# A change to a kernel

A Trainium2 kernel in Tile. Each change is traced through the code before it is run; then its result is given, and at the end why.

## The inputs

From the reference program:

~~~python
D_MODEL = 1024
BATCH = 1
SEQ = 1024
DEPTH = 1
DEC_BATCH = 1
DEC_SEQ = 64
PAST_LEN = 1024
CHUNK = 64
N_HEADS = 16
HEAD_DIM = 64
D_ATT = N_HEADS * HEAD_DIM
D_CONV = D_MODEL
CONV_W = 31
N_PAST_CHUNKS = 8
ATT_PAST = N_PAST_CHUNKS * CHUNK
REL_CLIP = 128
D_FF = 2816
FFN_W = 3
PLE_DIM = 256
N_IN = 2 * D_CONV + 3 * D_ATT + 2 * D_MODEL
SPLITS = [D_CONV, 2 * D_CONV, 2 * D_CONV + D_ATT, 2 * D_CONV + 2 * D_ATT, 2 * D_CONV + 3 * D_ATT]
EPS = 1e-6
NEG_INF = -1e30
kernel_name = "streaming_conformer_hybrid_step"
_first_inputs = setup_inputs
_narrow_inputs = setup_inputs
~~~

The reference program's inputs, by name, type and shape:

~~~text
x_prompt: float32 [1, 1024, 1024]
x_sample: float32 [1, 64, 1024]
p_prompt: float32 [1, 1, 1024, 256]
p_sample: float32 [1, 1, 64, 256]
cache_att_k: float32 [1, 1, 512, 16, 64]
cache_att_v: float32 [1, 1, 512, 16, 64]
state_conv: float32 [1, 1, 30, 1024]
state_ffn_conv: float32 [1, 1, 2, 2816]
norm_mix: float32 [1, 1024]
w_in: float32 [1, 1024, 7168]
conv_dw: float32 [1, 31, 1024]
conv_dw_b: float32 [1, 1024]
conv_ln_g: float32 [1, 1024]
conv_ln_b: float32 [1, 1024]
w_conv_out: float32 [1, 1024, 1024]
rel_table: float32 [1, 16, 257]
w_att_out: float32 [1, 1024, 1024]
b_gate: float32 [1, 2048]
w_out: float32 [1, 1024, 1024]
norm_ffn: float32 [1, 1024]
w_ffn_up: float32 [1, 1024, 5632]
ffn_dw: float32 [1, 3, 2816]
ffn_dw_b: float32 [1, 2816]
w_ffn_down: float32 [1, 2816, 1024]
norm_ple: float32 [1, 1024]
w_ple_gate: float32 [1, 1024, 1024]
w_ple_proj: float32 [1, 256, 1024]
norm_final: float32 [1024]
~~~

## The kernel

This version passes the check below. Parts that the changes do not touch are left out, as marked.

~~~python
from contextlib import ExitStack
import numpy as np
import concourse.bass as bass
import concourse.tile as tile
from concourse import mybir
from concourse._compat import with_exitstack
F32 = mybir.dt.float32
F32R = mybir.dt.float32r
AF = mybir.ActivationFunctionType
ALU = mybir.AluOpType
PSUM = bass.MemoryType.PSUM
DRAM = bass.MemoryType.DRAM
P = 128
D = 1024
KT = 8
SEQ = 1024
SMP = 64
T = SEQ + SMP
# ... lines 19 to 25 left out
GR = [(0, 384), (384, 384), (768, 320)]
CW_S = 2 * (CW - 1) + SEQ
UW = 1152
# ... lines 29 to 32 left out
KW = SEQ + PAST + SMP
RATIO = 0.46
ROWS = (0, 1, 2, 3)
HT = T // 2
GQ = [(272 * i, 272) for i in range(4)]
LAG = (1, 1, 4)
HDVE = {0: (1, 2, 3, 4), 1: (0, 1, 2, 4, 6), 2: (0, 2, 4, 6)}
WARM = 14
SUMS = {0: [(0, (0, 2, 4, 6)), (0, (1, 3, 5, 7))], 1: [(1, (0, 1, 2, 3, 4)), (0, (5, 6, 7))],
        2: [(1, (0, 1, 2, 3, 6)), (0, (4, 5, 7))]}
SQ = {-1: [(1, 0), (1, 1), (1, 2)], 0: [(1, 3)], 1: [(1, 4)], 2: [(1, 5), (1, 6)], 3: [(1, 7)], 6: [(2, 0)],
      7: [(2, 1)], 8: [(2, 2)], 9: [(2, 3), (2, 4)], 10: [(2, 5)], 11: [(2, 6), (2, 7)]}
ADD = {0: [(1, 1)], 1: [(1, 2)], 2: [(1, 3), (1, 4)], 3: [(1, 6)], 5: [(1, 7)], 8: [(2, 1), (2, 2)],
       10: [(2, 3)], 11: [(2, 5), (2, 6)], 12: [(2, 7)]}
# ... lines 47 to 54 stand in the diff
               ("b_gate", 16), ("norm_ffn", 8), ("ffn_dw", NF * 3), ("ffn_dw_b", NF), ("norm_ple", 8),
               ("norm_final", 8), ("state_conv", 8 * (CW - 1)), ("state_ffn", NF * 2)):
    PCOLS[_n] = _o
    _o += _c
NPAR = _o
@with_exitstack
def encoder_step(ctx: ExitStack, tc: tile.TileContext, I, O):
# ... lines 62 to 65 left out
    const = ctx.enter_context(tc.tile_pool(name="const", bufs=1))
    dram = ctx.enter_context(tc.tile_pool(name="dram", bufs=1, space=DRAM))
    wp = ctx.enter_context(tc.tile_pool(name="wp", bufs=2))
    xc = ctx.enter_context(tc.tile_pool(name="xc", bufs=8))
    ap_ = ctx.enter_context(tc.tile_pool(name="pa", bufs=8))
    ident = const.tile([P, P], F32, name="ident")
    cc = const.tile([P, NPAR + 4 * NF + 8], F32, name="cc")
    par = cc[:, 0:NPAR]
# ... lines 74 to 76 left out
    e_d = dram.tile([NH, 767], F32, name="e_d")
    f_d = [dram.tile([P, 767], F32, name="f_d") for _ in range(NH)]
    a_d = dram.tile([KT, P, 2, T], F32, name="a_d")
    s_d = dram.tile([16, P, T], F32, name="s_d")
    def pc(name, i):
        o = PCOLS[name] + i
        return par[:, o:o + 1]
    units = []
    w_in, w_up, w_down = I["w_in"], I["w_ffn_up"], I["w_ffn_down"]
# ... lines 86 to 88 left out
    def w_load():
        i = ws["loaded"]
        if i >= len(units):
            return
        src, k, _ = units[i]
        t = wp.tile([P, KT, P], F32, tag="raw", name="raw", bufs=2)
        dma_in(out=t[:, 0:k, :], in_=src)
        raws[i] = t
        ws["loaded"] += 1
    def w_split():
# ... lines 99 to 101 left out
        while ws["loaded"] <= i:
            w_load()
        _, k, big = units[i]
        raw = raws.pop(i)
        if big:
            pool, tag = (ap_, "pair") if big == "a" else (bp_[0], "pb")
            hl = pool.tile([P, 2, KT, P], F32R, tag=tag, name="wbig")
        else:
            hl = wp.tile([P, 2, KT, P], F32R, tag="whl", name="whl", bufs=2)
        nc.scalar.activation(out=hl[:, 0, 0:k, :], in_=raw[:, 0:k, :], func=AF.Copy)
        nc.vector.tensor_tensor(out=hl[:, 1, 0:k, :], in0=raw[:, 0:k, :], in1=hl[:, 0, 0:k, :].bitcast(F32),
                                op=ALU.subtract)
        hls[i] = hl
        ws["split"] += 1
    def w_use():
        i = ws["used"]
        while ws["split"] <= i:
            w_split()
        ws["used"] += 1
        return hls.pop(i)
    def w_ahead(n=1):
        while ws["split"] < min(ws["used"] + n, len(units)):
            w_split()
        while ws["loaded"] < min(ws["split"] + 2, len(units)):
            w_load()
    def mm3(ps, hl, rhs, c0, n, K=KT, hook=None, wsel=None):
        wsel = wsel or (lambda hl, s, k: hl[:, s, k, :])
        for k in range(K):
            r = rhs[k]
            nc.tensor.matmul(ps, lhsT=wsel(hl, 0, k), rhs=r[:, 0, c0:c0 + n], start=(k == 0), stop=False)
            nc.tensor.matmul(ps, lhsT=wsel(hl, 0, k), rhs=r[:, 1, c0:c0 + n], start=False, stop=False)
            nc.tensor.matmul(ps, lhsT=wsel(hl, 1, k), rhs=r[:, 0, c0:c0 + n], start=False, stop=(k == K - 1))
            if type(hook) is dict:
                if k in hook:
                    hook[k]()
            elif hook is not None and k == K // 2 - 1:
                hook()
    def split_into(dst, c0, n, src, scale=1.0):
        nc.scalar.activation(out=dst[:, 0, c0:c0 + n], in_=src, func=AF.Copy, scale=scale)
        nc.vector.scalar_tensor_tensor(out=dst[:, 1, c0:c0 + n], in0=src, scalar=scale,
                                       in1=dst[:, 0, c0:c0 + n].bitcast(F32), op0=ALU.mult, op1=ALU.subtract)
    misc = [None]
    def norm_parts(srcs, gain, R, n, dst, c0, tmp, on_dve=()):
        hn = {}
        def low(f, eng):
            eng.tensor_tensor(out=dst[f][:, 1, c0:c0 + n], in0=hn[f][:, 0:n],
                              in1=dst[f][:, 0, c0:c0 + n].bitcast(F32), op=ALU.subtract)
        for f in range(KT + 1):
            if f < KT:
# ... lines 151 to 153 left out
                nc.scalar.activation(out=dst[f][:, 0, c0:c0 + n], in_=hn[f][:, 0:n], func=AF.Copy)
# ... lines 155 to 158 left out
            yield
    def col_mean(acc_ap, n, name, add_eps, power):
        nt = (n + P - 1) // P
        ps = misc[0].tile([P, 512], F32, tag="m", name="st_ps")
        for t in range(nt):
            nc.tensor.matmul(ps[:, t:t + 1], lhsT=acc_ap[:, t * P:(t + 1) * P], rhs=ones, start=True, stop=True)
        nc.vector.tensor_scalar(out=sv[:, 0:nt], in0=ps[:, 0:nt], scalar1=EPS if add_eps else 0.0, scalar2=None,
                                op0=ALU.add)
# ... lines 167 to 170 left out
    def spread(col, n, ps=None):
        nt = (n + P - 1) // P
        if ps is None:
            ps = misc[0].tile([P, 512], F32, tag="m", name="sp_ps")
        for t in range(nt):
            nc.tensor.matmul(ps[:, t * P:(t + 1) * P], lhsT=col[:, t:t + 1].to_broadcast([P, P]), rhs=ident,
                             start=True, stop=True)
        return ps
    with tc.manual_schedule():
# ... lines 180 to 198 left out
        for f in range(8):
            units.append((I["w_conv_out"][f], KT, False))
        for f in range(8):
            units.append((I["w_att_out"][f], KT, False))
        for f in range(8):
            units.append((I["w_out"][f], KT, "a" if f >= 2 else False))
        chunks = [list(range(0, 7)), list(range(7, 13)), list(range(13, 18)), list(range(18, 22))]
        def late_units():
            for ch in chunks[:-1]:
                for f in range(8):
                    units.append((w_down[f][:, ch[0]:ch[-1] + 1, :], len(ch), False))
                    if ch is chunks[-2] and f in ROWS:
                        units.append((w_down[:, :, chunks[-1][ROWS.index(f)], :].rearrange("f p c -> p f c"), KT, "a"))
            for f in range(8):
# ... lines 213 to 226 stand in the diff
        at = att.enter_context(tc.tile_pool(name="att", bufs=1))
        pjp = att.enter_context(tc.tile_pool(name="pj", bufs=2, space=PSUM))
        ps_s = att.enter_context(tc.tile_pool(name="ps_s", bufs=1, space=PSUM))
        ps_t = att.enter_context(tc.tile_pool(name="ps_t", bufs=1, space=PSUM))
        ps_o = att.enter_context(tc.tile_pool(name="ps_o", bufs=1, space=PSUM))
# ... lines 232 to 237 stand in the diff
            return hsq[f % 2][:, f // 2 * 384:f // 2 * 384 + n]
        def head_small():
            rr = at.tile([NH, 257], F32, tag="sg", name="rr", bufs=2)
            dma_in(out=rr, in_=I["rel_rev"])
            et = at.tile([NH, 767], F32, tag="vst", name="et")
            nc.vector.tensor_scalar(out=et[:, 511:767], in0=rr[:, 0:256], scalar1=-1.0, scalar2=None, op0=ALU.mult)
            nc.vector.tensor_scalar(out=et[:, 0:511], in0=rr[:, 0:1].to_broadcast([NH, 511]), scalar1=-1.0,
# ... lines 245 to 261 left out
        def conv_jobs(f):
            def tap0():
                c_t[f] = xc.tile([P, CCOL], F32, tag="xc", name="c")
                u = u_t[f]
                nc.vector.tensor_scalar(out=c_t[f], in0=u[:, 0:CCOL], scalar1=pc("conv_dw", f * CW),
                                        scalar2=pc("conv_dw_b", f), op0=ALU.mult, op1=ALU.add)
            def tap(j):
                def go():
                    nc.vector.scalar_tensor_tensor(out=c_t[f], in0=u_t[f][:, j:j + CCOL],
                                                   scalar=pc("conv_dw", f * CW + j), in1=c_t[f],
                                                   op0=ALU.mult, op1=ALU.add)
# ... lines 273 to 283 left out
        def ln_add(f):
            def go():
                if f == 1:
                    st["acc"] = at.tile([P, UW], F32, tag="lnb", name="lacc")
                    nc.vector.memset(st["acc"][:, CCOL:UW], 0.0)
                a = c_t[0] if f == 1 else st["acc"][:, 0:CCOL]
                nc.vector.tensor_tensor(out=st["acc"][:, 0:CCOL], in0=a, in1=c_t[f], op=ALU.add)
            return go
        def ln_jobs():
            NT = (CCOL + P - 1) // P
            def mean(power):
                def go():
# ... lines 296 to 299 left out
                    st["v"] = at.tile([P, 12], F32, tag="lv", name="lv", bufs=3)
                    nc.vector.tensor_scalar(out=st["v"][:, 0:NT], in0=ps[:, 0:NT], scalar1=EPS if power else 0.0,
                                            scalar2=None, op0=ALU.add)
                    if power:
                        r = at.tile([P, 12], F32, tag="lv", name="lr", bufs=3)
                        h = at.tile([P, 12], F32, tag="lv", name="lh", bufs=3)
# ... lines 306 to 309 left out
            def spr(g):
                def go():
                    if g == 0:
                        st["B"] = at.tile([P, UW], F32, tag="lnb", name="lnb")
                    ps = misc[0].tile([P, 512], F32, tag="m", name="sp_ps")
                    for t in range(3):
                        nc.tensor.matmul(ps[:, t * P:(t + 1) * P],
                                         lhsT=st["v"][:, 3 * g + t:3 * g + t + 1].to_broadcast([P, P]), rhs=ident,
                                         start=True, stop=True)
                    nc.scalar.activation(out=st["B"][:, 384 * g:384 * g + 384], in_=ps[:, 0:384], func=AF.Copy)
                return go
            def center(f):
                return lambda: nc.vector.tensor_tensor(out=c_t[f], in0=c_t[f], in1=st["B"][:, 0:CCOL],
                                                       op=ALU.subtract)
            def square(f):
                def go():
                    if f == 0:
                        st["acc"] = xc.tile([P, UW], F32, tag="u", name="lacc2", bufs=2)
                        nc.vector.memset(st["acc"][:, CCOL:UW], 0.0)
                        st["sq"] = xc.tile([P, UW], F32, tag="u", name="lsq", bufs=2)
# ... lines 330 to 332 left out
            def add2(f):
                return lambda: nc.vector.tensor_tensor(out=st["acc"][:, 0:CCOL], in0=st["acc"][:, 0:CCOL],
                                                       in1=st["sq"][:, 0:CCOL], op=ALU.add)
            def scale(f):
                return lambda: nc.vector.tensor_tensor(out=c_t[f], in0=c_t[f], in1=st["B"][:, 0:CCOL], op=ALU.mult)
            def affine(f):
                return lambda: nc.scalar.activation(out=c_t[f], in_=c_t[f], func=AF.Identity,
                                                    scale=pc("conv_ln_g", f), bias=pc("conv_ln_b", f))
# ... lines 341 to 345 left out
            def silu(f):
                def go():
                    th = st["sq"] if f % 2 else st["acc"]
                    nc.vector.scalar_tensor_tensor(out=c_t[f], in0=th[:, 0:CCOL], scalar=1.0, in1=c_t[f],
                                                   op0=ALU.add, op1=ALU.mult)
# ... lines 351 to 382 left out
        ql = [at.tile([P, T], F32R, tag=f"QL{h}", name="QL") for h in range(2)]
# ... lines 384 to 407 left out
                nc.tensor.matmul(ps[0:m, x, 0:wm], lhsT=ql[h][:, q0:q0 + m], rhs=c["K"][h][:, a:a + wm],
                                 start=False, stop=True)
# ... lines 410 to 420 left out
        def step_T(st):
# ... lines 422 to 427 left out
            pt = at.tile([P, 640], F32, tag="pt", name="pt", bufs=2)
# ... lines 429 to 435 left out
        def step_PV(st):
            m, n, pt, h = st["m"], st["n"], st["pt"], st["h"]
# ... lines 438 to 499 left out
                b = at.tile([P, 640], F32, tag=f"bias{h}", name="bias")
# ... lines 501 to 506 left out
            kc_t[i] = at.tile([P, 576], F32, tag="vst", name="kc")
# ... lines 508 to 529 left out
        def job_begin(kind, i):
# ... lines 531 to 535 left out
            if kind == "k":
                if i < 7:
                    bias_rows(i + 1)
                cur[i]["K"] = [at.tile([P, KW], F32R, tag=f"K{h}", name="K") for h in range(2)]
# ... lines 540 to 549 left out
            ps_full = pjp.tile([P, 512], F32, tag="pj", name="pj")
# ... lines 551 to 553 left out
        def evac(kind, i, g, ps):
# ... lines 555 to 566 left out
                elif kind == "ga":
# ... lines 568 to 571 left out
                    if g == 2:
                        cst = at.tile([P, 2 * (CW - 1)], F32, tag="cst", name="cst")
                        nc.scalar.activation(out=cst[:, 0:30], in_=u[:, SEQ:SEQ + 30], func=AF.Copy, scale=0.5)
                        nc.scalar.activation(out=cst[:, 30:60], in_=u[:, CW_S + 64 - 30:CW_S + 64], func=AF.Copy,
# ... lines 576 to 578 left out
                elif kind == "s":
                    sg = at.tile([P, 384], F32, tag="sg", name="sg", bufs=2)
                    nc.scalar.activation(out=sg[:, 0:n], in_=ps, func=AF.Tanh, scale=0.5, bias=pc("b_gate", i))
                    dma_st(out=s_d[i][:, c0:c0 + n], in_=sg[:, 0:n])
                elif kind == "q":
                    c = cur[i]
                    for b in (0, 64):
                        for h in range(2):
                            a = 64 * h
                            o = a if b == 0 else 64 - a
                            nc.scalar.activation(out=c["Q"][h][o:o + 64, c0:c0 + n], in_=ps[a:a + 64], func=AF.Copy,
                                                 scale=-0.125)
                    for h in range(2):
                        a = 64 * h
                        q = c["Q"][h]
                        nc.vector.scalar_tensor_tensor(out=ql[h][a:a + 64, c0:c0 + n], in0=ps[a:a + 64],
                                                       scalar=-0.125, in1=q[a:a + 64, c0:c0 + n].bitcast(F32),
                                                       op0=ALU.mult, op1=ALU.subtract)
                elif kind == "k":
                    c = cur[i]
                    for h in range(2):
                        a = 64 * h
                        for o, w, d in segs(c0, n, 0, SEQ + PAST):
                            nc.scalar.activation(out=c["K"][h][a:a + 64, d:d + w], in_=ps[a:a + 64, o:o + w],
                                                 func=AF.Copy)
                    for h in range(2):
                        a, b = (0, 64) if h == 0 else (64, 0)
                        kt = c["K"][h]
                        for o, w, d in segs(c0, n, 0, SEQ + PAST):
                            nc.vector.tensor_tensor(out=kt[b:b + 64, d:d + w], in0=ps[a:a + 64, o:o + w],
                                                    in1=kt[a:a + 64, d:d + w].bitcast(F32), op=ALU.subtract)
                    if g == 1:
                        c["kst"] = at.tile([P, 576], F32, tag="vst", name="kst")
                        nc.scalar.activation(out=c["kst"][:, 0:256], in_=ps[:, 128:384], func=AF.Copy)
                    elif g == 2:
                        nc.scalar.activation(out=c["kst"][:, 256:576], in_=ps, func=AF.Copy)
                        dma_st(out=O["k_new"][i], in_=c["kst"])
                elif kind == "v":
                    c = cur[i]
                    if g == 0:
                        c["v"] = at.tile([P, 13, P], F32, tag="v", name="v")
                        c["vst"] = at.tile([P, T], F32, tag="vst", name="vst")
                        dma_in(out=c["v"][:, 8:12, :], in_=I["v_cache"][i])
                    nc.scalar.activation(out=c["vst"][:, c0:c0 + n], in_=ps, func=AF.Copy)
                    def vt(c=c, c0=c0, n=n, g=g):
                        tp = ps_m.tile([P, 512], F32, tag="m", name="v_ps")
                        nt = 3 if g < 2 else 2
                        for t in range(nt):
                            nc.tensor.transpose(tp[:, t * P:(t + 1) * P], c["vst"][:, c0 + t * P:c0 + (t + 1) * P], ident)
                        if g == 2:
                            nc.tensor.transpose(tp[0:64, 2 * P:3 * P], c["vst"][:, SEQ:T], ident)
                        b = c0 // P
                        nc.scalar.activation(out=c["v"][:, b:b + nt, :].rearrange("p t c -> p (t c)"),
                                             in_=tp[:, 0:nt * P], func=AF.Copy)
                        if g == 2:
                            nc.scalar.activation(out=c["v"][0:64, 12, :], in_=tp[0:64, 2 * P:3 * P], func=AF.Copy)
                            dma_st(out=O["v_new"][i], in_=c["vst"][:, 512:T])
# ... lines 636 to 640 left out
        wz = at.tile([P, 512], mybir.dt.bfloat16, tag="sg", name="wz", bufs=2)
        nc.vector.memset(wz, 0.0)
        def warm(n):
            ps = ps_s.tile([P, 2, 512], F32, tag="s", name="warm")
            for _ in range(n):
                nc.tensor.matmul(ps[:, 0, :], lhsT=wz[:, 0:P], rhs=wz, start=True, stop=True)
        stat, tot = {}, {}
        def head_acc(g, f):
            c0, n = GR[g]
            eng, fs = next(x for x in SUMS[g] if f in x[1])
            sq = sq_of(g, f)
            if n < 384 and f == fs[0]:
                nc.gpsimd.memset(hsq[f % 2][:, f // 2 * 384 + n:f // 2 * 384 + 384], 0.0)
            nc.scalar.activation(out=sq, in_=xt[f][:, c0:c0 + n], func=AF.Square)
        def head_add(g, f):
            eng, fs = next(x for x in SUMS[g] if f in x[1])
            if f != fs[0]:
                sq = sq_of(g, f)
                a = sq_of(g, fs[0])
                (nc.gpsimd if eng else nc.vector).tensor_tensor(out=a, in0=a, in1=sq, op=ALU.add)
# ... lines 661 to 668 left out
        def head_tot(g, j):
            ps = stat[g][:, 3 * j:3 * j + 3]
            if g not in tot:
                tot[g] = 0
                nc.vector.tensor_scalar(out=sv, in0=ps, scalar1=EPS, scalar2=None, op0=ALU.add)
            else:
                nc.vector.tensor_tensor(out=sv, in0=sv, in1=ps, op=ALU.add)
# ... lines 676 to 679 left out
        def head_spread(g):
            pool, tag = (ps_t, "t") if g == 1 else (ps_o, "o")
            w = 1024 if g == 1 else 512
            hd[g] = spread(hd[g], GR[g][1], pool.tile([P, w], F32, tag=tag, name="hr_ps"))
        def par_scale(nm, w, fac):
            o = PCOLS[nm]
            nc.vector.tensor_scalar(out=par[:, o:o + w], in0=par[:, o:o + w], scalar1=fac, scalar2=None, op0=ALU.mult)
        w2 = [wp.tile([P, 2, KT, P], F32R, tag="whl", name="whl", bufs=2) for _ in range(2)]
        def w_hi(u, a, b):
            nc.scalar.activation(out=w2[u][:, 0, a:b, :], in_=raws[u][:, a:b, :], func=AF.Copy)
        def w_lo(u, a, b, eng):
            eng.tensor_tensor(out=w2[u][:, 1, a:b, :], in0=raws[u][:, a:b, :],
                              in1=w2[u][:, 0, a:b, :].bitcast(F32), op=ALU.subtract)
        parts, acc = {}, {}
        def begin(g):
            c0, n = GR[g]
            parts[g] = norm_parts([xt[f][:, c0:c0 + n] for f in range(KT)], "norm_mix", hd[g], n, hT, c0,
                                  lambda: at.tile([P, 640], F32, tag="s", name="hn", bufs=3), HDVE[g])
            two = ps_s.tile([P, 2, 512], F32, tag="s", name="pj") if g == 1 else None
            for x, kind in enumerate(("gb", "ga")):
                t = two[:, x, :] if g == 1 else pjp.tile([P, 512], F32, tag="pj", name="pj")
                acc[kind, g] = t[:, 0:n]
        def prod(kind, g, k):
            c0, n = GR[g]
# ... lines 704 to 707 left out
        def pre(sl):
            for g, f in SQ.get(sl, ()):
                head_acc(g, f)
            for g, f in ADD.get(sl, ()):
                head_add(g, f)
            if sl == 6:
                for nm, w, fac in (("conv_dw", 8 * CW, 0.5), ("conv_ln_g", 8, 0.5), ("conv_ln_b", 8, 0.5),
                                   ("b_gate", 16, 0.5), ("state_conv", 8 * (CW - 1), 2.0)):
                    par_scale(nm, w, fac)
        def post(sl):
            for g, j in COL.get(sl, ()):
                head_col(g, j)
            for g, j in TOT.get(sl, ()):
                head_tot(g, j)
# ... lines 722 to 744 stand in the diff
                if k == 0:
                    begin(g)
                next(parts[g])
                pre(sl)
                if k == KT - 1:
                    next(parts[g])
            if 0 <= sl - 1 < 3 * KT:
                prod("gb", *divmod(sl - 1, KT))
            for x in range(3):
# ... lines 754 to 759 stand in the diff
                        evac(kind, 0, x, acc[kind, x])
            if sl == 4:
                raws.pop(0), raws.pop(1)
            if sl == 3 * KT:
                w_ahead(1)
        head_small()
        xt = None
        for kind, i in order_1a[2:-1]:
            job(kind, i)
        while pipe or stages["t"] or stages["pv"] or stages["at"] or pe_bg or bg:
            tick()
        att.close()
        bp = ctx.enter_context(tc.tile_pool(name="pb", bufs=8, reuse_waits="tile"))
        pj = ctx.enter_context(tc.tile_pool(name="pj2", bufs=6, space=PSUM, reuse_waits="tile"))
        pm = ctx.enter_context(tc.tile_pool(name="pm2", bufs=2, space=PSUM, reuse_waits="tile"))
        misc[0] = pm
        bp_[0] = bp
        def pjt():
            return pj.tile([P, 512], F32, tag="pj", name="pj")
        cs = []
        def cs_split(f):
            t = bp.tile([P, 2, T], F32R, tag="pb", name="cs")
            split_into(t, 0, SEQ, c_t[f][:, 0:SEQ])
            split_into(t, SEQ, SMP, c_t[f][:, CCOL - SMP:CCOL])
            cs.append(t)
        hl = w_use()
        sgl = xc.tile([P, T], F32, tag="u", name="sgl", bufs=2)
        for g, (c0, n) in enumerate(GR):
            ps = pjt()
# ... lines 789 to 793 left out
            nc.scalar.activation(out=sgl[:, c0:c0 + n], in_=ps[:, 0:n], func=AF.Tanh, scale=0.5,
                                 bias=pc("b_gate", 15))
# ... lines 796 to 798 left out
        def load_tg(i):
            if i < 16:
                tg_t[i] = xc.tile([P, T], F32, tag="u", name="tg", bufs=2)
# ... lines 802 to 805 left out
        def load_ap():
            t = ap_.tile([P, 2, T], F32R, tag="pair", name="aP")
# ... lines 808 to 810 left out
        for f in range(KT):
            hl = w_use()
            tg = tg_t.pop(f)
            t1.append(xc.tile([P, T], F32, tag="xc", name="t1"))
            for g, (c0, n) in enumerate(GR):
                ps = pjt()
                mm3(ps[:, 0:n], hl, cs, c0, n)
                nc.vector.scalar_tensor_tensor(out=t1[f][:, c0:c0 + n], in0=tg[:, c0:c0 + n], scalar=1.0,
                                               in1=ps[:, 0:n], op0=ALU.add, op1=ALU.mult)
# ... lines 820 to 825 left out
        for f in range(KT):
            hl = w_use()
            tg = tg_t.pop(8 + f)
            mp = bp.tile([P, 2, T], F32R, tag="pb", name="mp")
            m_p.append(mp)
            for g, (c0, n) in enumerate(GR):
                ps = pjt()
                mm3(ps[:, 0:n], hl, aP, c0, n)
                tv, gv = t1[f][:, c0:c0 + n], tg[:, c0:c0 + n]
                nc.vector.scalar_tensor_tensor(out=gv, in0=gv, scalar=1.0, in1=ps[:, 0:n], op0=ALU.add, op1=ALU.mult)
                nc.vector.tensor_tensor(out=tv, in0=tv, in1=gv, op=ALU.add)
                split_into(mp, c0, n, tv, scale=0.5)
# ... lines 838 to 840 left out
            x = xc.tile([P, T], F32, tag="xc", name="x")
            dma_st(out=x, in_=I["x"][:, f, :])
# ... lines 843 to 847 left out
        q_d = dram.tile([NF, P, T], F32, name="q_d")
        x_d = dram.tile([KT, P, T], F32, name="x_d")
        def new_acc(w):
            acc = xc.tile([P, UW], F32, tag="u", name="acc3", bufs=2)
            tmp_[0] = xc.tile([P, UW], F32, tag="u", name="tmp3", bufs=2)
            if w == 384:
                nc.vector.memset(acc[:, T:UW], 0.0)
            accs.clear()
            accs.update({g: acc[:, w * g:w * g + w] for g in range((T + w - 1) // w)})
# ... lines 857 to 862 left out
        def mmg(ps, hl, rhs, c0, n, K=KT, **kw):
            mm3(ps, hl, rhs, c0, n, K=K, **kw)
            clk[0] += 3 * K * (150 if n > 300 else 126)
            run_later()
        def resid(f, c0, n, ps, first, g):
            xv = xr[f][:, c0:c0 + n]
            nc.vector.tensor_tensor(out=xv, in0=xv, in1=ps, op=ALU.add)
            sumsq(f, c0, n, first, g)
        def sumsq(f, c0, n, first, g):
# ... lines 872 to 874 left out
            else:
                sq = tmp384()
                nc.scalar.activation(out=sq[:, 0:n], in_=xv, func=AF.Square)
                nc.vector.tensor_tensor(out=accs[g][:, 0:n], in0=accs[g][:, 0:n], in1=sq[:, 0:n], op=ALU.add)
        def norm_to(g, gain, dst, d1=4500, d2=4000, step=0):
            c0, n = GR[g]
# ... lines 881 to 888 left out
            for f in range(KT + 1):
                later.append((clk[0] + d1 + d2 + f * step, lambda: next(st["it"])))
            later.append((clk[0] + d1 + d2 + KT * step, lambda: normed.add((gain, g))))
# ... lines 892 to 896 left out
        def part(nm, kt, s, c, n):
            if nm in ("B11", "B12", "T1"):
# ... lines 899 to 904 left out
        def hi(nm, kt, c, n, src):
            nc.scalar.activation(out=part(nm, kt, 0, c, n), in_=src, func=AF.Copy)
# ... lines 907 to 957 left out
        wq = {}
# ... lines 959 to 963 left out
                    t = wp.tile([P, KT, P], F32, tag="raw", name="raw", bufs=2)
# ... lines 965 to 972 left out
        def w_high(i, nm):
            nc.scalar.activation(out=wq[i, nm][:, 0], in_=w_src(i, nm), func=AF.Copy)
        def w_low(i, nm):
            q = wq[i, nm]
            less(q[:, 1], w_src(i, nm), q[:, 0].bitcast(F32))
# ... lines 978 to 984 left out
        def w_one():
            return xc.tile([P, 2, 4, P], F32R, tag="xc", name="wq1")
# ... lines 987 to 997 left out
        def banks():
            return [pjt()[:, 0:272] for _ in range(2)]
        new_acc(272)
        whl = [w_use(), None]
        for f in range(2):
            if f:
                whl[1] = w_use()
            for g, (c0, n) in enumerate(GQ):
                ps = pjt()
                mmg(ps[:, 0:n], whl[f], m_p, c0, n)
                resid(f, c0, n, ps[:, 0:n], f == 0, g)
                w_ahead(1 if f == 0 else 1 + 2 * g)
        whl = [w_use() for _ in range(6)]
        for g, (c0, n) in enumerate(GQ):
            for f in range(2, KT):
                ps = pjt()
                mmg(ps[:, 0:n], whl[f - 2], m_p, c0, n)
# ... lines 1015 to 1019 left out
            if g == 0:
                up_load(0)
                for x in "12":
                    wq[0, f"A{x}1"], wq[0, f"A{x}2"] = w_two()
                    for k in "12":
                        w_high(0, f"A{x}{k}")
                    for k in "12":
                        w_low(0, f"A{x}{k}")
                up_load(1, (0,))
            if g == 1:
                for s in range(2):
                    xb["T2", s] = ap_.tile([P, 2, T], F32R, tag="pair", name="bq")
        run_later(force=True)
        dma_st(out=O["k_keep"], in_=I["k_old"])
        dma_st(out=O["v_keep"], in_=I["v_old"])
# ... lines 1035 to 1037 left out
        x4 = ap_.tile([P, 2, T], F32R, tag="pair", name="bq")
        px[1] = ap_.tile([P, PAIR], F32, tag="pair", name="ug")
        for s in range(2):
            xb["T3", s] = ap_.tile([P, 2, T], F32R, tag="pair", name="bq")
        x5 = ap_.tile([P, 2, T], F32R, tag="pair", name="bq")
# ... lines 1043 to 1052 left out
        def put(i, where, pss):
            for j in range(2):
                w, c = pieces(j, where), 0
                for d, n in zip(place(i, where, j, w), w):
                    nc.scalar.activation(out=d, in_=pss[j][:, c:c + n], func=AF.Copy)
                    c += n
        def add(i, out, pss, other):
            for j in range(2):
                w, c = pieces(j, out, other), 0
                for d, x, n in zip(place(i, out, j, w), place(i, other, j, w), w):
                    nc.vector.tensor_tensor(out=d, in0=pss[j][:, c:c + n], in1=x, op=ALU.add)
                    c += n
        def u_begin(i):
# ... lines 1066 to 1068 left out
            nc.gpsimd.tensor_copy(ut[:, 2 + SEQ:4 + SEQ], par[:, o:o + 2])
        def conv_a(i):
# ... lines 1071 to 1073 left out
            if i < 2:
                ct[i] = xc.tile([P, UW], F32, tag="u", name="ct", bufs=2)
            else:
                ct[i] = xc.tile([P, CCOL], F32, tag="xc", name="ct")
            t = ct[i][:, 0:W]
            nc.scalar.activation(out=t, in_=ut[:, 0:W], func=AF.Identity, scale=pc("ffn_dw", 3 * i),
                                 bias=pc("ffn_dw_b", i))
            for j in (1, 2):
                nc.vector.scalar_tensor_tensor(out=t, in0=ut[:, j:j + W], scalar=pc("ffn_dw", 3 * i + j), in1=t,
                                               op0=ALU.mult, op1=ALU.add)
            nc.scalar.activation(out=t, in_=t, func=AF.Gelu)
        def conv_b(i):
# ... lines 1086 to 1090 left out
            dma_st(out=q_d[i], in_=ut[:, UPW:UPW + T])
# ... lines 1092 to 1101 left out
        for t, x in ((x4, 1), (x5, 2)):
            for k in "12":
                q = t[:, :, HT * (k == "2"):HT * (k == "2") + 512]
                wq[1, f"A{x}{k}"] = q.rearrange("p s (k c) -> p s k c", k=4)
        def split_1(x):
            for k in "12":
                w_high(1, f"A{x}{k}")
            for k in "12":
                w_low(1, f"A{x}{k}")
# ... lines 1111 to 1115 left out
        for _ in range(3):
            next(q3)
        split_1(2)
        for _ in q3:
# ... lines 1120 to 1127 left out
        SRC = {"T1": (0, 1), "T2": (4, 1), "T3": (0, 0), "T4": (4, 0)}
        def comb(nm):
            f, h = SRC[nm]
            for kt in range(5):
                if kt < 4:
                    hi(nm, kt, 0, HT, xh(f + kt, h, 0, HT))
                if kt:
                    lo(nm, kt - 1, 0, HT, xh(f + kt - 1, h, 0, HT))
        comb("T2")
        comb("T3")
        def prep_a(i):
            wq[i, "A11"], wq[i, "S2"] = w_two()
            w_high(i, "A11")
            w_sum(i, "S1")
            w_low(i, "A11")
            w_sum(i, "S2")
# ... lines 1144 to 1149 stand in the diff
            wq[i, "S1"], wq[i, "S3"] = w_two()
# ... lines 1151 to 1161 stand in the diff
            w_high(i, "S4")
            w_low(i, "S4")
        gs_of = {}
        def g_load(i, pool, tag):
            t = pool.tile([P, 2, T], F32R, tag=tag, name="gp")
            dma_st(out=t[:, 1, :].bitcast(F32), in_=q_d[i])
            gs_of[i] = t
        def g_split(i):
            t = gs_of[i]
            nc.scalar.activation(out=t[:, 0, :], in_=t[:, 1, :].bitcast(F32), func=AF.Copy)
            nc.vector.tensor_tensor(out=t[:, 1, :], in0=t[:, 1, :].bitcast(F32), in1=t[:, 0, :].bitcast(F32),
                                    op=ALU.subtract)
        plain(0, 1, 1)
        conv_a(0)
        plain(0, 2, 1)
        up_load(2, (0,))
        conv_b(0)
        up_load(2, (1,))
        prep_a(2)
# ... lines 1181 to 1193 stand in the diff
                up_load(3, (1,))
            if not last:
                u_begin(i + 1)
            prep_c(i)
            add(i, "g1", both(banks(), i, "S2", "T2"), "g0")
            if i == 2:
                comb("T4")
            if not last:
                prep_a(i + 1)
            add(i, "u0", both(banks(), i, "A12", "B21"), "g0")
            A = both(banks(), i, "S1", "T1")
            add(i, "u1", A, "g1")
            add(i, "g0", both(banks(), i, "S3", "T3"), "g1")
            add(i, "g1", A, "g0")
            if not last:
                prep_b(i + 1)
                if i + 2 < NF:
                    up_load(i + 2)
            else:
                late_units()
                w_ahead(2)
                for k in range(4):
                    g_load(k, bp, "pb")
                for k in range(4):
                    g_split(k)
            add(i, "u1", both(banks(), i, "S4", "B22"), "u1")
            if last:
                for k in range(4, 7):
                    g_load(k, bp, "pb")
            else:
                conv_a(i)
            add(i, "g0", both(banks(), i, "A22", "T4"), "g0")
            if last:
                for k in range(4, 7):
                    g_split(k)
                conv_a(i)
        conv_b(NF - 1)
        dma_st(out=O["ffn_new"], in_=fst)
        xr = []
# ... lines 1233 to 1254 stand in the diff
                h, l = gs[k][:, 0, c0:c0 + n], gs[k][:, 1, c0:c0 + n]
                nc.tensor.matmul(ps, lhsT=hl[:, 0, k, :], rhs=h, start=k == 0, stop=False)
                nc.tensor.matmul(ps, lhsT=hl[:, 0, k, :], rhs=l, start=False, stop=False)
                nc.tensor.matmul(ps, lhsT=hl[:, 1, k, :], rhs=h, start=False, stop=k == K - 1)
        def x_add(f, g, ps):
            c0, n = GR[g]
# ... lines 1261 to 1267 stand in the diff
            nxt = {}
            for f, i in zip(fetch[ci], chunks[ci + 1]):
                nxt.setdefault(f, []).append(i)
            f0 = 0
            if ci == 0:
                w2_ = [w_use(), None]
                w2_[1] = w_use()
                pss = {}
                for ks in (range(0, 4), range(4, K)):
                    for f in range(2):
                        for g in range(3):
                            if ks[0] == 0:
                                pss[f, g] = pjt()[:, 0:GR[g][1]]
                            down(pss[f, g], w2_[f], gs, g, ks, K)
# ... lines 1282 to 1288 left out
            for f in range(f0, KT):
                hl = w_use()
                for g, (c0, n) in enumerate(GR):
                    ps = pjt()
                    down(ps[:, 0:n], hl, gs, g, range(K), K)
                    x_add(f, g, ps[:, 0:n])
                    if g == 0:
                        w_ahead(1 if ci < 2 else 2)
                    if g == 1 and f in nxt:
                        pool, tag = (bp, "pb") if ci == 1 else (ap_, "pair")
                        for i in nxt[f]:
                            g_load(i, pool, tag)
                for i in nxt.get(f - 1, ()):
# ... lines 1302 to 1325 stand in the diff
        def fin(g):
            c0, n = GR[g]
            st = {}
            def s1():
                st["rv"] = col_mean(accs[g], n, "n", True, True)
            def s2():
                R = spread(st["rv"], n)
                for f in range(KT):
                    xv = xr[f][:, c0:c0 + n]
                    nc.vector.scalar_tensor_tensor(out=xv, in0=xv, scalar=pc("norm_final", f), in1=R[:, 0:n],
                                                   op0=ALU.mult, op1=ALU.mult)
                    dma_in(out=O["y"][:, f, c0:c0 + n], in_=xv)
            later.append((clk[0] + 4500, s1))
            later.append((clk[0] + 8500, s2))
        def ple(f, g, hl):
            c0, n = GR[g]
# ... lines 1342 to 1352 stand in the diff
            sumsq(f, c0, n, f == 0, g)
        whl = [w_use() for _ in range(2)]
        for j, (f, g) in enumerate(((0, 0), (0, 1), (1, 0), (1, 1), (0, 2), (1, 2))):
            ple(f, g, whl[f])
            if j >= 2:
                w_ahead(j - 1)
        whl = [w_use() for _ in range(6)]
# ... lines 1360 to 1364 left out
_OUTS = {
    "y": (P, KT, T), "k_new": (KT, P, 576), "v_new": (KT, P, 576), "k_keep": (448, D), "v_keep": (448, D),
    "conv_new": (P, KT, 60), "ffn_new": (P, NF, 4),
}
def kernel(**inputs):
# ... lines 1370 to 1378 left out
    def pv(v):
        return v.reshape(-1, P).T
# ... lines 1381 to 1384 left out
    par = np.concatenate([
# ... lines 1386 to 1389 left out
    ins = {
        "x": fm(xall), "p": fm(pall), "par": par, "ident": np.eye(P, dtype=np.float32),
        "rel_rev": a["rel_table"][0][:, ::-1],
        "k_cache": kc.T.reshape(KT, P, PAST),
# ... lines 1394 to 1398 left out
        "w_ple_proj": wt(a["w_ple_proj"][0]).transpose(1, 0, 2, 3),
# ... lines 1400 to 1402 left out
    I = {k[3:]: nc.dram_tensor(k, v.shape, mybir.dt.from_np(v.dtype), kind="ExternalInput").ap()
         for k, v in ins.items()}
    O = {k: nc.dram_tensor(f"out_{k}", s, F32, kind="ExternalOutput").ap() for k, s in _OUTS.items()}
    with tile.TileContext(nc) as tc:
        encoder_step(tc, I, O)
    r = _run(nc, [ins], core_ids=[0]).results[0]
    o = {k: np.asarray(r[f"out_{k}"]) for k in _OUTS}
    y = o["y"].transpose(2, 1, 0).reshape(T, D)
    kn = o["k_new"].reshape(D, 576).T
    vn = o["v_new"].reshape(D, 576).T
# ... lines 1413 to 1423 left out
~~~

## The check

Each version is built for the chip and then run in the instruction-level simulator with its race detector on. The run must end, and the outputs must be finite and agree with the reference within bounds. A version can fail by a data race, a semaphore race, a deadlock, NaN or inf, wrong values, a read of memory that it has not written, or a refusal by the build. The simulator fills memory that was never written with NaN and refuses most reads of bytes that still belong to an earlier tile. Tile gives a tile its slot at its first write; tiles of one tag take their slots in the order in which the code first writes them, while other ready work may be reordered; a deadlock over slots is found when the kernel is built.

## Change 1, to the kernel above

~~~diff
--- before.py
+++ after.py
@@ -47,8 +47,8 @@
 COL = {5: [(1, 0), (1, 1)], 13: [(2, 0), (2, 1)]}
 TOT = COL
 SPR = {6: 1, 14: 2}
+PSL = {1: (6, 0, "t"), 2: (6, 1, "t"), 3: (6, 2, "s"), 4: (7, 0, "s"), 5: (7, 1, "t"), 6: (7, 2, "s")}
 EV = (2, 3)
-W2 = (6, 6)
 PCOLS = {}
 _o = 0
 for _n, _c in (("norm_mix", 8), ("conv_dw", 8 * CW), ("conv_dw_b", 8), ("conv_ln_g", 8), ("conv_ln_b", 8),
@@ -213,14 +213,7 @@
                 units.append((I["w_ple_gate"][f], KT, "a" if 2 <= f < 6 else False))
         hT = [ap_.tile([P, 2, T], F32R, tag="pair", name="hT") for _ in range(KT)]
         xt = [xc.tile([P, CCOL], F32, tag="xc", name="xt") for _ in range(KT)]
-        for g, (c0, n) in enumerate(GR):
-            for f in range(KT):
-                dma_in(out=xt[f][:, c0:c0 + n], in_=I["x"][:, f, c0:c0 + n])
-            if g == 0:
-                w_load()
-                dma_in(out=ident, in_=I["ident"])
-                dma_in(out=par, in_=I["par"])
-                w_load()
+        p_d = dram.tile([KT, P, T], F32, name="p_d")
         nc.vector.memset(ones, 1.0 / D)
         nc.vector.memset(mhalf, -0.5)
         att = ExitStack()
@@ -232,6 +225,68 @@
         ps_m = att.enter_context(tc.tile_pool(name="ps_m", bufs=1, space=PSUM))
         misc[0] = ps_m
         hsq = [at.tile([P, KW], F32, tag=f"K{h}", name="hsq") for h in range(2)]
+        praw = [xc.tile([P, UW], F32, tag="u", name="praw", bufs=2) for _ in range(2)]
+        ppt = [[at.tile([P, UW if tg == "lnb" else T], F32R, tag=tg, name="pp") for tg in tgs]
+               for tgs in (("Q0", "Q1"), ("vst", "lnb"))]
+        wraw = at.tile([P, 6, 2, P], F32, tag="v", name="wraw")
+        wpr = [at.tile([P, 2, 2, P], F32R, tag="pt", name="wpr", bufs=2) for _ in range(2)]
+        wpr += [at.tile([P, 2, 2, P], F32R, tag=f"bias{h}", name="wpr") for h in range(2)]
+        def p_load(g):
+            c0, n = GR[g]
+            for k in range(2):
+                dma_in(out=praw[k][:, c0:c0 + n], in_=I["p"][:, k, c0:c0 + n])
+        def wp_load(f):
+            dma_in(out=wraw[:, f % 6], in_=I["w_ple_proj"][:, f])
+        def x_load(g, fs):
+            c0, n = GR[g]
+            for f in fs:
+                dma_in(out=xt[f][:, c0:c0 + n], in_=I["x"][:, f, c0:c0 + n])
+        p_load(0)
+        wp_load(0)
+        wp_load(1)
+        p_load(1)
+        p_load(2)
+        x_load(0, range(0, 4))
+        wp_load(2)
+        wp_load(3)
+        x_load(0, range(4, 8))
+        dma_in(out=ident, in_=I["ident"])
+        wp_load(4)
+        wp_load(5)
+        w_load()
+        dma_in(out=par, in_=I["par"])
+        w_load()
+        x_load(1, range(KT))
+        x_load(2, range(KT))
+        def p_split(g):
+            c0, n = GR[g]
+            for k in range(2):
+                nc.scalar.activation(out=ppt[k][0][:, c0:c0 + n], in_=praw[k][:, c0:c0 + n], func=AF.Copy)
+            for k in range(2):
+                nc.vector.tensor_tensor(out=ppt[k][1][:, c0:c0 + n], in0=praw[k][:, c0:c0 + n],
+                                        in1=ppt[k][0][:, c0:c0 + n].bitcast(F32), op=ALU.subtract)
+        def wp_split(f):
+            w = wpr[f % 4]
+            nc.scalar.activation(out=w[:, 0], in_=wraw[:, f % 6], func=AF.Copy)
+            nc.vector.tensor_tensor(out=w[:, 1], in0=wraw[:, f % 6], in1=w[:, 0].bitcast(F32), op=ALU.subtract)
+            if f < 2:
+                wp_load(f + 6)
+        def p_proj(f, gs=range(3), ps_of=None):
+            w = wpr[f % 4]
+            for g in gs:
+                c0, n = GR[g]
+                ps = ps_of if ps_of is not None else pjp.tile([P, 512], F32, tag="pj", name="pj")
+                for k in range(2):
+                    h, l = [x[:, c0:c0 + n] for x in ppt[k]]
+                    nc.tensor.matmul(ps[:, 0:n], lhsT=w[:, 0, k, :], rhs=h, start=k == 0, stop=False)
+                    nc.tensor.matmul(ps[:, 0:n], lhsT=w[:, 0, k, :], rhs=l, start=False, stop=False)
+                    nc.tensor.matmul(ps[:, 0:n], lhsT=w[:, 1, k, :], rhs=h, start=False, stop=k == 1)
+                sg = praw[1][:, c0:c0 + n]
+                if (3 * f + g) % 2:
+                    nc.vector.tensor_copy(sg, ps[:, 0:n])
+                else:
+                    nc.scalar.activation(out=sg, in_=ps[:, 0:n], func=AF.Copy)
+                dma_st(out=p_d[f][:, c0:c0 + n], in_=sg)
         hd = {}
         def sq_of(g, f):
             n = GR[g][1]
@@ -722,23 +777,41 @@
             if sl in SPR:
                 head_spread(SPR[sl])
         warm(WARM)
-        for f in range(KT):
-            head_acc(0, f)
-            head_add(0, f)
-        w_hi(0, 0, KT)
+        p_split(0)
+        wp_split(0)
+        p_split(1)
+        p_split(2)
+        wp_split(1)
+        p_proj(0)
+        def acc0(fs):
+            for f in fs:
+                head_acc(0, f)
+                head_add(0, f)
+        acc0((0, 1))
+        p_proj(1)
+        wp_split(2)
+        acc0((2, 3))
+        p_proj(2)
+        wp_split(3)
+        acc0((4, 5, 6, 7))
+        p_proj(3)
         head_col(0, 0)
         head_tot(0, 0)
         head_col(0, 1)
         head_tot(0, 1)
+        wp_split(4)
+        p_proj(4)
+        w_hi(0, 0, KT)
+        head_spread(0)
         w_lo(0, 0, KT, nc.vector)
+        wp_split(5)
         w_hi(1, 0, KT)
         w_lo(1, 0, 4, nc.gpsimd)
         w_lo(1, 4, KT, nc.gpsimd)
-        warm(W2[0])
-        head_spread(0)
-        warm(W2[1])
+        p_proj(5)
         pre(-1)
         ws["split"] = ws["used"] = 2
+        p_ps = {}
         for sl in range(3 * KT + 3 + LAG[2]):
             g, k = divmod(sl, KT)
             if g < 3:
@@ -754,6 +827,15 @@
                 if 0 <= sl - LAG[x] - KT * x < KT:
                     prod("ga", x, sl - LAG[x] - KT * x)
             post(sl)
+            if sl in (0, 2):
+                wp_split(6 + sl // 2)
+            if sl in PSL:
+                f, g, x = PSL[sl]
+                if x not in p_ps:
+                    p_ps[x] = (ps_t if x == "t" else ps_s).tile([P, 2, 512], F32, tag=x, name="p_ps")
+                    p_ps[x + "n"] = 0
+                p_proj(f, (g,), p_ps[x][:, p_ps[x + "n"] % 2, :])
+                p_ps[x + "n"] += 1
             for x in range(3):
                 for kind, lag in (("gb", 1 + EV[0]), ("ga", LAG[x] + EV[1])):
                     if sl - lag == KT * x + KT - 1:
@@ -1144,6 +1226,9 @@
             w_high(i, "S2")
             w_low(i, "S2")
         def prep_b(i):
+            wq[i, "A12"] = w_one()
+            w_high(i, "A12")
+            w_low(i, "A12")
             wq[i, "A22"] = w_one()
             w_high(i, "A22")
             w_low(i, "A22")
@@ -1151,11 +1236,8 @@
             w_high(i, "S1")
             w_sum(i, "S3")
             w_high(i, "S3")
-            wq[i, "A12"] = w_one()
-            w_high(i, "A12")
             w_low(i, "S1")
             w_low(i, "S3")
-            w_low(i, "A12")
         def prep_c(i):
             wq[i, "S4"] = w_one()
             w_sum(i, "S4")
@@ -1181,13 +1263,13 @@
         u_begin(2)
         plain(1, 1, 1)
         plain(1, 2, 1)
+        comb("T1")
+        prep_b(2)
         conv_a(1)
         for i in range(2, NF):
             last = i == NF - 1
             put(i, "g0", both(banks(), i, "A11", "B11"))
             if i == 2:
-                comb("T1")
-                prep_b(2)
                 up_load(3, (0,))
             conv_b(i - 1)
             if i == 2:
@@ -1233,22 +1315,7 @@
         for f in range(KT):
             xr.append(xc.tile([P, T], F32, tag="xc", name="x"))
             dma_st(out=xr[f], in_=x_d[f])
-        pP, wpp, h3, rows = [], [], [], []
-        def ple_prep():
-            praw = bp.tile([P, 2, T], F32, tag="pb", name="praw")
-            dma_st(out=praw, in_=I["p"])
-            wraw = bp.tile([P, KT, 2, P], F32, tag="pb", name="wraw")
-            dma_st(out=wraw, in_=I["w_ple_proj"])
-            yield
-            for k in range(2):
-                t = bp.tile([P, 2, T], F32R, tag="pb", name="pP")
-                split_into(t, 0, T, praw[:, k, :])
-                pP.append(t)
-                yield
-            wpp.extend(bp.tile([P, KT, 2, P], F32R, tag="pb", name="wpp") for _ in range(2))
-            nc.scalar.activation(out=wpp[0], in_=wraw, func=AF.Copy)
-            nc.vector.tensor_tensor(out=wpp[1], in0=wraw, in1=wpp[0].bitcast(F32), op=ALU.subtract)
-            yield
+        h3, rows, p2t = [], [], []
         def down(ps, hl, gs, g, ks, K):
             c0, n = GR[g]
             for k in ks:
@@ -1261,7 +1328,6 @@
             xv = xr[f][:, c0:c0 + n]
             nc.vector.tensor_tensor(out=xv, in0=xv, in1=ps, op=ALU.add)
         fetch = {0: (0, 1, 2, 3, 4, 5), 1: (0, 1, 2, 3, 4), 2: (3, 3, 4, 4)}
-        ple_it = ple_prep()
         for ci, ch in enumerate(chunks[:-1]):
             gs = [gs_of[i] for i in ch]
             K = len(ch)
@@ -1302,24 +1368,23 @@
                     g_split(i)
                 if ci == 0 and f == 2:
                     g_split(nxt[0][0])
-                if ci == 2:
-                    if f < 2:
-                        next(ple_it)
-                    if f in ROWS:
-                        rows.append(w_use())
+                if ci == 2 and f in ROWS:
+                    rows.append(w_use())
         new_acc(384)
         gs = [gs_of[i] for i in chunks[-1]]
         nk = len(gs)
         h3.extend(gs)
+        h3.extend([bp.tile([P, 2, T], F32R, tag="pb", name="h3") for _ in range(KT - nk)])
+        for j in range(4):
+            t = bp.tile([P, 2, T], F32, tag="pb", name="p2t")
+            for k in range(2):
+                dma_st(out=t[:, k, :], in_=p_d[2 * j + k])
+            p2t.append(t)
         for g, (c0, n) in enumerate(GR):
             for f in range(KT):
                 ps = pjt()
                 mmg(ps[:, 0:n], rows, gs, c0, n, K=nk, wsel=lambda r, s, k, f=f: r[k][:, s, f, :])
                 resid(f, c0, n, ps[:, 0:n], f == 0, g)
-                if g == 0 and f in (0, 3):
-                    next(ple_it)
-                if g == 0 and f == 5:
-                    h3.extend([bp.tile([P, 2, T], F32R, tag="pb", name="h3") for _ in range(KT - nk)])
             norm_to(g, "norm_ple", h3, 3600 if g < 1 else 4500, 1800, 1500 if g < 2 else 1200)
             if g == 0:
                 w_ahead(1)
@@ -1342,11 +1407,9 @@
             need("norm_ple", g)
             ps = pjt()
             mmg(ps[:, 0:n], hl, h3, c0, n)
-            p2 = pjt()
-            mmg(p2[:, 0:n], None, pP, c0, n, K=2, wsel=lambda _, s, k, f=f: wpp[s][:, f, k, :])
             z = tmp384()
             nc.scalar.activation(out=z[:, 0:n], in_=ps[:, 0:n], func=AF.Tanh, scale=0.5)
-            nc.vector.scalar_tensor_tensor(out=z[:, 0:n], in0=z[:, 0:n], scalar=1.0, in1=p2[:, 0:n], op0=ALU.add,
+            nc.vector.scalar_tensor_tensor(out=z[:, 0:n], in0=z[:, 0:n], scalar=1.0, in1=p2t[f // 2][:, f % 2, c0:c0 + n], op0=ALU.add,
                                            op1=ALU.mult)
             xv = xr[f][:, c0:c0 + n]
             nc.vector.scalar_tensor_tensor(out=xv, in0=z[:, 0:n], scalar=0.5, in1=xv, op0=ALU.mult, op1=ALU.add)
~~~

### Trace

1. The hunks, in order.
- H1: adds `PSL`, drops `W2`.
- H2: removes the `x`, `ident`, `par` and two `w_load()` loads; adds DRAM tile `p_d` [8,128,T].
- H3: adds `praw` (xc, tag "u", 2 tiles), `ppt` (tags Q0, Q1, vst, lnb), `wraw` (tag "v"), `wpr` (pt twice, bias0, bias1), reissues the loads, defines `p_split`, `wp_split`, `p_proj`.
- H4: new head order with `p_proj(0..5)` on `pjp` tag "pj"; two `warm` calls removed.
- H5: in the `sl` loop, `wp_split(6)`, `wp_split(7)` and `p_proj` on new PSUM tiles of tags "t" and "s".
- H6, H7: `A12` moves to the top of `prep_b`.
- H8: `comb("T1")` and `prep_b(2)` move ahead of `conv_a(1)`.
- H9 to H11: `ple_prep` and its `next` calls go; `h3` extension moves up; four `p2t` tiles (tag "pb") load `p_d`.
- H12: `ple` reads `p2t` in place of PSUM `p2`.

2. H2/H3 loads. `x_load` covers groups 0, 1, 2 for all eight `f`; `ident`, `par` and both `w_load()` remain. `p_load(0..2)` writes `praw[k][:, 0:1088]` of 1152 columns, and `p_split` reads the same ranges. The old `praw` was `[P, 2, T]` loaded from `I["p"]`, so `I["p"][:, k, c0:c0+n]` is in bounds. The old `wraw` was `[P, KT, 2, P]`, so `I["w_ple_proj"][:, f]` is `[P, 2, P]`, matching `wraw[:, f % 6]`.

3. SBUF space. Per partition: `ppt` T*4 = 4352 bytes, and tag "vst" already holds `[P, T]` F32. "lnb" 4608 equals `lacc`. `wraw` 6*2*128*4 = 6144 against `v` 13*128*4 = 6656. `wpr` 2048 against `pt` and `bias` 640*4 = 2560. The Q tiles are declared in left-out lines; `c["Q"][h][.., c0:c0 + n]` reaches column 1088, so 4352 fits. PSUM: "s" is already `[P, 2, 512]`, and "t" already has `w = 1024`. No tag grows.

4. What `p_proj` reads and writes. It reads `ppt[k]` and `wpr[f % 4]`, and stages through `sg = praw[1][:, c0:c0 + n]`. Does staging destroy raw `p` too early? `p_split(0)`, `(1)`, `(2)` are all traced before `p_proj(0)`, so the overwrite follows the reads as a tracked write-after-read on one tile. Each later `f` overwrites the same range after the `dma_st` that read it, again on one tile. The matmul group has `start=k == 0` on the first of six and writes one bank.

5. Weight rotation. `wp_split(0)` frees `wraw[:, 0]` and loads f=6 into it; `wp_split(1)` loads f=7 into index 1. `wp_split(6)` at sl=0 reads index 0 and writes `wpr[2]`, last read by `p_proj(2)`. `wp_split(7)` at sl=2 reads index 1 and writes `wpr[3]`. `wp_split(4)` follows `p_proj(0)`, and `wp_split(5)` follows `p_proj(1)`. `PSL` uses f=6 at sl 1, 2, 3 and f=7 at sl 4, 5, 6, each after its split. All 24 (f, g) pieces of `p_d` get written.

6. Tag "pj", bufs=2. The 18 tiles of `p_proj(0..5)` are each evacuated at once. `begin(0)` then takes both slots, which is why f=6, 7 go to other tags.

7. Tag "t", bufs=1. `p_ps["t"]` is first written at sl=1 (half 0), then sl=2 (half 1), then sl=5 (count 2, half 0). `head_spread(1)` takes "t" in `post(6)`, after the last use at sl=5. The release depends only on the uses up to the sl=5 evacuation. Closed by `SPR = {6: 1, 14: 2}`.

8. Tag "s" in `ps_s`, bufs=1. The `warm` tile is finished before the loop. `p_ps["s"]` is written at sl=3, 4, 6. `two` in `begin(1)` is created at sl=8 and first written by `prod("gb", 1, 0)` at sl=9. No overlap. The `hn` tag "s" belongs to pool `at`, a different pool. The halves `[:, 0]` and `[:, 1]` are separate 2 KiB banks; the Trainium skill page "PSUM — Partial Sum Buffer" puts collisions at bank × quadrant, and a rewrite of one half waits on its reader through the tile.

9. Borrowed SBUF tags: does a later owner write first while the borrower is still needed? `ppt` and `wpr` are last read at sl=6; `praw[1]` by the sl=6 store; `wraw` at sl=2. First `evac` for x=0: "gb" lag 1+2 = 3 gives sl = 10, "ga" lag 1+3 = 4 gives sl = 11. `head_small` takes "vst" after the loop, and `job` takes Q, bias, pt, v later still. The allocation of `u` on tag "u" for job 0 and the `ql` initialisation are in left-out lines. On the printed lines every successor is written after sl=6. `praw[0]` is released after `p_split(2)`, leaving one "u" slot free even earlier.

10. Head statistics. `acc0` keeps f order 0..7; `head_add` adds into `fs[0]`, written first in each set. `head_col`, `head_tot`, `head_spread(0)` keep their order. `w_hi(0)` precedes `w_lo(0)`, and `w_hi(1)` precedes both GpSimd `w_lo` calls, whose operands are all SBUF. The removed `warm` calls carried no data.

11. H6/H7. `A12` is allocated, `w_high` then `w_low`, before `A22`. Both come from `w_one()` on tag "xc"; the count per trip is unchanged. `A12` is also read earlier than `A22` in the loop, so write order now matches use order.

12. H8: can `prep_b(2)` before `conv_a(1)` starve a slot? `wq[2, "S1"], wq[2, "S3"] = w_two()` now is written before `both(banks(), 2, "A11", "B11")`. For i≥2, `prep_b(i + 1)` likewise runs before the A11 product of trip i+1, so `A11`/`S2` and `S1`/`S3` being live together is the loop's steady pattern. What differs is that `plain(1, ..)` holds weights; those are in `x4`, `x5`, not in slots that `prep_b(2)` takes, and its matmuls are traced before the moved lines. `comb("T1")` overwrites storage selected by `part`; the body of `part` and of `plain` is left out. Its new place is still after both `plain(1, ..)` calls; it crosses only `conv_a(1)` and the B11 product. `part` tests `("B11", "B12", "T1")` together, and T1 was written right after the B11 product of i=2. B11 is read again at every later i after `comb("T1")`, so T1 cannot alias B11. B12 is not read in the loop. `ct[1]` uses tag "u", apart from `w_one`. `prep_b(2)` sources were loaded by `up_load(2, (0,))` and `(1,)`, both earlier.

13. Tag "pb", bufs=8, at the tail. Chunk 2 (13..17) loads at ci=1 into "pb": five tiles. The last chunk loads at ci=2 into "pair". `nk` = 4, so `h3` adds four "pb" tiles and `p2t` four more: eight. Write order: `p2t[0..3]` by DMA first, then the `h3` tiles in `norm_to`. `p2t[0..2]` take the three spare slots, `p2t[3]` waits for a chunk-2 tile, released by `down` matmuls traced earlier. The four `h3` tiles take the remaining four. Late units use "whl" or "pair" ("a"), not "pb". The total is exactly 8, with no cycle. The waiting `dma_st` blocks its queue only until earlier matmuls end, and those need only earlier DMAs.

14. H12. `p2t[f // 2][:, f % 2]` holds `p_d[2j + k]` = `p_d[f]`. Both inputs are SBUF F32 starting at partition 0. `p_d` is a Tile DRAM tile, so the load waits on the stores. The value is the same three-term product as before, copied in F32.

15. Weighing. No printed line gives a certain fault. The riskiest new access is the staging through `praw[1]` with both "u" slots borrowed, closed by all three `p_split` calls preceding `p_proj(0)` and the last use at sl=6 preceding the first `evac` at sl=10. Next is the exactly full "pb" tag of step 13. The residual risk is a slot deadlock from allocations in left-out lines. The forecast is a pass.

Verdict before the run: it passes the check (chance of passing: 66 in 100).

### Result

The version passed the check. It also gave the right result on a Trainium2 chip.

## Why change 1 passed

A near version deadlocked:

~~~text
DeadlockException: Deadlock detected!
Tile raw_799 (needed by I-800, InstDMACopy from kernel.py::95) is waiting for a slot of tag 'raw' (without tag= or offset=, a tile's tag is its name) of pool 'wp' (bufs=2); all of that tag's slots are held by raw_792, raw_797.
Tile pj_488 (needed by I-489, InstMatmult from kernel.py::281) is waiting for a slot of tag 'pj' (without tag= or offset=, a tile's tag is its name) of pool 'pj' (bufs=2); all of that tag's slots are held by pj_431, pj_432.
If the tiles on a line above must be live at the same time, raise bufs= for their tag or give some of them another tag.
  line 1462, in kernel: with tile.TileContext(nc) as tc:
~~~

From that version to this one:

~~~diff
--- before.py
+++ after.py
@@ -48,5 +48,5 @@
 TOT = COL
 SPR = {6: 1, 14: 2}
-PSL = {4: 6, 8: 7}
+PSL = {1: (6, 0, "t"), 2: (6, 1, "t"), 3: (6, 2, "s"), 4: (7, 0, "s"), 5: (7, 1, "t"), 6: (7, 2, "s")}
 EV = (2, 3)
 PCOLS = {}
@@ -272,9 +272,9 @@
             if f < 2:
                 wp_load(f + 6)
-        def p_proj(f, gs=range(3)):
+        def p_proj(f, gs=range(3), ps_of=None):
             w = wpr[f % 4]
             for g in gs:
                 c0, n = GR[g]
-                ps = pjp.tile([P, 512], F32, tag="pj", name="pj")
+                ps = ps_of if ps_of is not None else pjp.tile([P, 512], F32, tag="pj", name="pj")
                 for k in range(2):
                     h, l = [x[:, c0:c0 + n] for x in ppt[k]]
@@ -812,4 +812,5 @@
         pre(-1)
         ws["split"] = ws["used"] = 2
+        p_ps = {}
         for sl in range(3 * KT + 3 + LAG[2]):
             g, k = divmod(sl, KT)
@@ -827,7 +828,13 @@
                     prod("ga", x, sl - LAG[x] - KT * x)
             post(sl)
+            if sl in (0, 2):
+                wp_split(6 + sl // 2)
             if sl in PSL:
-                wp_split(PSL[sl])
-                p_proj(PSL[sl])
+                f, g, x = PSL[sl]
+                if x not in p_ps:
+                    p_ps[x] = (ps_t if x == "t" else ps_s).tile([P, 2, 512], F32, tag=x, name="p_ps")
+                    p_ps[x + "n"] = 0
+                p_proj(f, (g,), p_ps[x][:, p_ps[x + "n"] % 2, :])
+                p_ps[x + "n"] += 1
             for x in range(3):
                 for kind, lag in (("gb", 1 + EV[0]), ("ga", LAG[x] + EV[1])):
~~~

The easiest place to break is the PSUM target for f=6 and f=7, which are projected inside the `sl` loop. Pool `pjp` has `bufs=2`, and `begin(0)` takes both "pj" slots for `acc["gb", 0]` and `acc["ga", 0]`. These are first written at sl=1 and evacuated only at sl=10 and sl=11.

The near version's `PSL = {4: 6, 8: 7}` asked for a third "pj" tile at sl=4. The message has `pj_488` waiting while `pj_431, pj_432` hold both slots. Line 281 of that version is the first matmul of `p_proj`, and in the printed code only `begin` creates two tiles of pool `pj` back to back, so the holders are those two accumulators. Their remaining `prod` matmuls, at sl=5 to 8, are traced after the waiting one, and `tc.manual_schedule()` makes each engine issue its instructions in the order written. The `raw_799` line is likely a knock-on stall. The build produced no program.

The deciding rule comes from the message: a PSUM tag cannot have more live tiles than `bufs`.

This version passes `ps_of`, so `ps = ps_of if ps_of is not None else pjp.tile(...)` skips "pj". The `p_ps` tiles borrow "t" at sl=1, 2, 5 and "s" at sl=3, 4, 6. Both end before the next owners write: `head_spread(1)` in `post(6)`, and `two` at sl=9. The `p_proj(0..5)` calls still use "pj", protected by finishing before `begin(0)`.

The trace in hindsight. Steps 6 to 8 decided it: they found both "pj" slots held from `begin(0)` and checked the borrowed "t" and "s" lifetimes. Step 15 ranked the `praw[1]` staging and "pb" as riskiest and omitted this place.

Step 11 is false in "write order now matches use order": `A12` is read before S1 and S3, these before `A22`, yet `A22` is still written before S1 and S3.

Steps 3 (Q size), 9 (`u`, `ql`) and 12 (`part`, `plain`, `w_two`, `up_load`) rested on left-out lines. The successful build settles the slot doubts of steps 9, 12, 13 and 15, including the full eight "pb" slots.

To carry over. When new matmuls are moved into a loop where accumulators stay open over many trips, count the live tiles of the PSUM tag at that trip against `bufs`. For a borrowed single-slot tag, check that its last use is traced before the next owner's first write.
